# A change to a kernel

A Trainium2 kernel in raw Bass. Each change is traced through the code before it is run; then its result is given, and at the end why.

## The inputs

From the reference program:

~~~python
D_MODEL = 1024
BATCH = 1
SEQ = 256
DEPTH = 2
DEC_BATCH = 1
DEC_SEQ = 64
PAST_LEN = 512
CHUNK = 64
Q_BLOCK = 128
RET_HEADS = 4
RET_DK = D_MODEL // 16
RET_DV = 2 * RET_DK
DIFF_HEADS = 4
DIFF_DH = D_MODEL // 16
DIFF_DV = 2 * DIFF_DH
D_FF = ((8 * D_MODEL // 3 + 255) // 256) * 256
ROPE_THETA = 10000.0
EPS = 1e-6
N_SUB = 3
RET_QK_W = RET_HEADS * RET_DK
RET_V_W = RET_HEADS * RET_DV
DIFF_QK_W = DIFF_HEADS * 2 * DIFF_DH
DIFF_V_W = DIFF_HEADS * DIFF_DV
IN_SIZES = (RET_QK_W, RET_QK_W, RET_V_W, RET_V_W, DIFF_QK_W, DIFF_QK_W, DIFF_V_W)
D_IN = sum(IN_SIZES)
MIX_W = RET_V_W + DIFF_V_W
kernel_name = "hybrid_retention_diffattn_streaming_step"
_drawn_inputs = setup_inputs
def setup_inputs(seed: int = 0) -> dict:
    key = jax.random.key(seed)
    ks = jax.random.split(key, 20)
    f32 = jnp.float32
    nrm = lambda k, shp, s: jax.random.normal(k, shp, f32) * s
    return {
        "x_prompt": nrm(ks[0], (BATCH, SEQ, D_MODEL), 1.0),
        "x_sample": nrm(ks[1], (DEC_BATCH, DEC_SEQ, D_MODEL), 1.0),
        "cache_k": nrm(ks[2], (DEPTH, DEC_BATCH, PAST_LEN, DIFF_HEADS, 2, DIFF_DH), 1.0),
        "cache_v": nrm(ks[3], (DEPTH, DEC_BATCH, PAST_LEN, DIFF_HEADS, DIFF_DV), 1.0),
        "state_ret": nrm(ks[4], (DEPTH, DEC_BATCH, RET_HEADS, RET_DK, RET_DV), 0.5),
        "c_prompt": nrm(ks[5], (BATCH, D_MODEL), 1.0),
        "c_sample": nrm(ks[6], (DEC_BATCH, D_MODEL), 1.0),
        "w_ada": nrm(ks[7], (DEPTH, D_MODEL, N_SUB * 3 * D_MODEL), 0.5 * D_MODEL ** -0.5),
        "b_ada": nrm(ks[8], (DEPTH, N_SUB * 3 * D_MODEL), 0.01),
        "g_norm": 1.0 + nrm(ks[9], (DEPTH, N_SUB, D_MODEL), 0.01),
        "w_ff_up": nrm(ks[10], (DEPTH, 2, D_MODEL, 2 * D_FF), D_MODEL ** -0.5),
        "w_ff_down": nrm(ks[11], (DEPTH, 2, D_FF, D_MODEL), D_FF ** -0.5),
        "w_in": nrm(ks[12], (DEPTH, D_MODEL, D_IN), D_MODEL ** -0.5),
        "w_out": nrm(ks[13], (DEPTH, MIX_W, D_MODEL), MIX_W ** -0.5),
        "g_qk": 1.0 + nrm(ks[14], (DEPTH, 2, DIFF_DH), 0.01),
        "w_lambda": nrm(ks[15], (DEPTH, 4, DIFF_DH), 0.1),
        "g_sub": 1.0 + nrm(ks[16], (DEPTH, DIFF_DV), 0.01),
    }
def setup_inputs(seed=0):
    import zlib
    import numpy as np
    out = dict(_drawn_inputs(seed))
    spreads = {}
    factors = {'g_norm': 4.153, 'g_qk': 5.415, 'w_lambda': 8.0, 'g_sub': 23.549, 'cache_k': 8.0}
    for name, (base, spread) in spreads.items():
        noise = np.random.default_rng([zlib.crc32(name.encode()), seed]).standard_normal(out[name].shape)
        drawn = base * np.exp(spread * noise) if base else spread * noise
        out[name] = __import__('jax').numpy.asarray(drawn.astype(out[name].dtype))
    for name, factor in factors.items():
        out[name] = (out[name] * factor).astype(out[name].dtype)
    return out
~~~

## The kernel

This version passes the check below. Parts that the changes do not touch are left out, as marked.

~~~python
from contextlib import ExitStack, nullcontext
import concourse.bass as bass
from concourse import mybir
import numpy as np
F32 = mybir.dt.float32
F32R = mybir.dt.float32r
ALU = mybir.AluOpType
ACT = mybir.ActivationFunctionType
AX = mybir.AxisListType
P = 128
EPS = 1e-6
CHUNK = 64
# ... lines 13 to 15 left out
SEQ = 256
DEC = 64
TOK = SEQ + DEC
KB = D // P
D_FF = 2816
FB = D_FF // P
# ... lines 22 to 24 left out
ROWS = [P, P, DEC]
TILE0 = [0, P, SEQ]
GROUPS = [(0, SEQ), (SEQ, TOK)]
UP, DOWN, IN, OUT = FB, KB, 12, 4
S_UP1, S_DOWN1, S_IN, S_OUT = 0, UP, UP + DOWN, UP + DOWN + IN
S_UP2 = S_OUT + OUT
S_DOWN2 = S_UP2 + UP
STEPS = S_DOWN2 + DOWN
W_STD = 8 * P
W_DOWN = FB // 2 * P
W_POOL_UP, W_POOL_DOWN = 4 * P, W_DOWN - P
POOL_STEPS = UP + DOWN - 2
ADA_BLOCKS = 18
ADA_FIRST = 6
ADA_PE = 4
ADA_AHEAD = ADA_FIRST - ADA_PE
RQK, RV, RG, DQ, DK, DVAL = range(6)
# ... lines 42 to 47 stand in the diff
T_ALL = 2640
NEG = -1e30
def shape_tables():
    t = np.zeros((P, T_ALL), np.float32)
    t[:, T_ID:T_ID + P] = np.eye(P)
    ret_freq = (1.0 / (np.float32(10000.0) ** np.linspace(0.0, 1.0, 32, dtype=np.float32))).astype(np.float32)
    rope_freq = (1.0 / (np.float32(10000.0) ** (np.arange(0, 64, 2, dtype=np.float32) / 64))).astype(np.float32)
    g = np.log1p(-np.exp2(-5.0 - np.arange(HEADS)))
    for tile in range(3):
        pos = (np.arange(P) + (PAST if tile == 2 else tile * P)).astype(np.float32)
        a = (pos[:, None] * rope_freq[None, :]).astype(np.float64)
        t[:, T_DC + 64 * tile:T_DC + 64 * tile + 64] = np.concatenate([np.cos(a), np.cos(a)], 1)
        t[:, T_DS + 64 * tile:T_DS + 64 * tile + 64] = np.concatenate([-np.sin(a), np.sin(a)], 1)
        a = (pos[:, None] * ret_freq[None, :]).astype(np.float64)
        c = np.repeat(np.cos(a), 2, 1)
        s = np.stack([-np.sin(a), np.sin(a)], -1).reshape(P, 64)
        for part, f in enumerate((1.0, DH ** -0.5)):
# ... lines 65 to 83 left out
def encoder(nc, x_prompt, x_sample, cache_k, cache_v, state_ret, c_prompt, c_sample, w_ada, b_ada, g_norm,
# ... lines 85 to 101 left out
    with ExitStack() as ctx:
        def sb(name, shape, dt=F32):
            return ctx.enter_context(nc.sbuf_tensor(name, shape, dt))
        def sem(name):
            return ctx.enter_context(nc.semaphore(name))
# ... lines 107 to 111 left out
        h_hi = sb("h_hi", [P, KB, TOK], F32R)
        h_lo = sb("h_lo", [P, KB, TOK], F32R)
# ... lines 114 to 173 left out
        ps = ctx.enter_context(nc.psum_tensor("ps", [P, 8, 512], F32))
# ... lines 175 to 179 left out
        banks_free = sem("banks_free")
# ... lines 181 to 232 left out
        mix_turned, mix_hi, mix_lo = sem("mix_turned"), sem("mix_hi"), sem("mix_lo")
        y_turned, y_copied = sem("y_turned"), sem("y_copied")
        block = ctx.enter_context(nc.Block())
        def wait_apart(eng, which, value):
            eng.wait_ge(which, value)
            eng.sem_inc(passed, 1)
        def ada_plan(f):
            if f == 0:
                return [(6, 0), (8, 2)], (11, 5), [(12, 6), (13, 7), (14, 8), (15, 9)]
            return [(16, 10), (0, 12)], (3, 15), [(4, 16), (5, 17), None, None]
        def if_next(eng, l, b):
            return eng.If(l < DEPTH - 1) if b < ADA_FIRST else nullcontext()
        def half_cols(s):
            s %= STEPS
# ... lines 247 to 249 left out
        def pool_cols(s):
            s %= STEPS
# ... lines 252 to 271 left out
        @block.sync
        def _(sp):
# ... lines 274 to 279 left out
            def load(l, s, j, parts):
# ... lines 281 to 283 left out
                nn = l * (STEPS // 2) + s // 2 + j
# ... lines 285 to 302 left out
            def load_ffn(l, f, s0):
                bodies, last_up, downs = ada_plan(f)
# ... lines 305 to 310 left out
                def next_layer(v):
                    with sp.If(l < DEPTH - 1):
                        load(l, STEPS + v, 0, up_parts(DEPTH - 1, 0, v))
                def pair(block, load_next):
                    for v in range(2):
                        load_next(v)
                        if block:
                            with if_next(sp, l, block[0]):
                                load_ada(l, *block, 2 * v)
                                load_ada(l, *block, 2 * v + 1)
                pair(last_up, lambda v: load_down(l, f, s0 + UP + v, v, 0))
                with sp.Fori(0, 2) as j:
                    for v in range(2):
                        load_down(l, f, s0 + UP + 2 + v, 2 + v + 2 * j, j)
                        with if_next(sp, l, downs[0][0]):
                            load_ada(l, *downs[0], 2 * v, j)
                            load_ada(l, *downs[0], 2 * v + 1, j)
                pair(downs[2], lambda v: load_down(l, f, s0 + UP + 6 + v, 6 + v, 0))
                pair(downs[3], (lambda v: load_in(l, v)) if f == 0 else next_layer)
            def load_in(l, i):
                cb, kh = IN_ORDER[i // 2], i % 2
                load(l, S_IN + i, 0, [((hf * W_STD, (hf + 1) * W_STD, 2),
                                       in_d[l, :, 4 * kh + 2 * hf:4 * kh + 2 * hf + 2, cb * 512:cb * 512 + 512])
                                      for hf in range(2)])
# ... lines 335 to 339 left out
                    .then_inc(first_landed[q % 2], 16)
                load_ada(0, ADA_PE + q // 4, ADA_PE + q // 4 - ADA_FIRST, q % 4)
                if q in (3, 5):
                    load(0, S_UP1 + q // 5, 0, up_parts(0, 0, q // 5))
            with sp.Fori(0, DEPTH) as l:
                wait_apart(sp, param_used, l + 1)
                for dst, src in (
                        (param_rows[0:72, :], b_ada[l].rearrange("(r p) -> r p", p=P)),
                        (param_rows[72:96, :], g_norm[l].rearrange("s (k p) -> (s k) p", p=P)),
                        (lam_rows[:], w_lambda[l].rearrange("a b -> (a b)").partition_broadcast(P)),
                        (gqk_rows[:], g_qk[l].rearrange("a b -> (a b)").partition_broadcast(P)),
                        (gsub_rows[:], g_sub[l].partition_broadcast(P)),
                        (layer_c[:], layer_consts[l].partition_broadcast(P))):
                    sp.dma_start(dst, src).then_inc(param_landed, 16)
# ... lines 354 to 363 stand in the diff
                        sp.wait_ge(step_done, l * STEPS + S_OUT + 2)
                        sp.dma_start(state_in[0:DH], st_d[l]).then_inc(state_landed, 16)
                        sp.dma_start(cache_val, cv_d[l]).then_inc(values_landed, 16)
                    load(l, S_OUT + i, 0, [((hf * W_STD, (hf + 1) * W_STD, 4),
                                            out_d[l, :, 4 * hf:4 * hf + 4, i * 256:i * 256 + 256])
                                           for hf in range(2)])
                for i in range(2):
                    load_up(l, 1, S_UP2 + i, i, 0)
                load_ffn(l, 1, S_UP2)
        @block.tensor
        def _(pe):
            pe.sem_inc(step_done, 2)
            pe.wait_ge(const_landed, 48)
            pe.transpose(ps[:, 7, 0:16], c_rows[:], ident[0:16, 0:16]).then_inc(c_turned, 1)
# ... lines 378 to 394 left out
            def half_ready(l, s, j, hf):
                nn = l * (STEPS // 2) + s // 2 + j
# ... lines 397 to 400 left out
            def banks(l, s, j):
                nn = l * (STEPS // 2) + s // 2 + j
                pe.wait_ge(banks_free, 2 * nn + s % 2 + 1)
            def turn_acc(l, place, j=0):
                pe.wait_ge(acc_ready, ADA_AHEAD + l * ADA_BLOCKS + place + j + 1)
                for g in range(2):
                    for c in range(4):
                        mm = pe.transpose(ps[:, 4 + g, c * P:(c + 1) * P], ada_acc[:, g, c * P:(c + 1) * P], ident)
                mm.then_inc(acc_turned, 1)
            def up_step(l, s, j, between=None):
                u = s % 2
                banks(l, s, j)
                def block(hf, k):
                    o = hf * W_STD + k * P
                    return three(ps[:, 2 * u + hf, 0:TOK], w_hi[u][:, o:o + P], w_lo[u][:, o:o + P],
                                 h_hi[:, k, :], h_lo[:, k, :], k == 0, k == KB - 1)
                for hf in range(2):
                    if hf == 1 and between:
                        between()
                    half_ready(l, s, j, hf)
                    for k in range(KB):
                        mm = block(hf, k)
                mm.then_inc(step_done, 1)
            def first_up_steps(l, s):
                def heads(u, hf, k):
                    o, out = hf * W_STD + k * P, ps[:, 2 * u + hf, 0:TOK]
                    pe.matmul(out, w_hi[u][:, o:o + P], h_hi[:, k, :], start=(k == 0), stop=False)
                    pe.matmul(out, w_lo[u][:, o:o + P], h_hi[:, k, :], start=False, stop=False)
                def tails(u, hf, k):
                    o = hf * W_STD + k * P
                    return pe.matmul(ps[:, 2 * u + hf, 0:TOK], w_hi[u][:, o:o + P], h_lo[:, k, :],
# ... lines 432 to 449 left out
            def down_step(l, s, j, f, first, between=None):
                u = s % 2
                banks(l, s, j)
                for hf in range(2):
                    if hf == 1 and between:
                        between()
# ... lines 456 to 463 left out
            def ffn(l, f, s0):
                sq0 = KB + l * 3 * KB + (0 if f == 0 else 2 * KB)
                bodies, last_up, downs = ada_plan(f)
                def turn_next(block, j=0):
                    if block:
                        with if_next(pe, l, block[0]):
                            turn_acc(l, block[1], j)
                first_up_steps(l, s0)
                for v in range(2, 8):
                    up_step(l, s0 + v, 0, (lambda: turn_next(bodies[0])) if v == 4 else None)
                for v in range(4):
                    up_step(l, s0 + 8 + v, 0, (lambda: turn_next(bodies[0], 1)) if v == 0 else None)
                with pe.Fori(0, 2) as j:
                    for v in range(4):
                        up_step(l, s0 + 12 + v, 2 * j, (lambda: turn_next(bodies[1], j)) if v == 0 else None)
                for v in (UP - 2, UP - 1):
                    up_step(l, s0 + v, 0, (lambda: turn_next(bodies[1], 2)) if v == UP - 2 else None)
                d0 = s0 + UP
# ... lines 482 to 488 stand in the diff
                    wait_apart(pe, turn_copied, l * 16 + n - 1)
                for b in range(blocks):
                    mm = pe.transpose(ps[0:parts, 6 + n % 2, b * P:b * P + rows], src[0:rows, b * parts:(b + 1) * parts],
                                      ident[0:rows, 0:rows])
                mm.then_inc(turned, 1)
            def turn_nth(l, n):
                if n < 4:
                    pe.wait_ge(cache_landed, 16 * l + 16)
                    turn(l, n, scratch[:, n, :], P)
                elif n < 10:
                    t = (n - 4) % 3
                    wait_apart(pe, nat_ready, l * 9 + n - 3)
                    turn(l, n, (k_nat if n < 7 else q_nat)[:, t, :], ROWS[t])
                else:
# ... lines 503 to 515 stand in the diff
                    for kk in range(2):
                        k = 4 * kh + 2 * hf + kk
                        o = hf * W_STD + kk * 512
                        wh, wl = w_hi[s % 2][:, o:o + 512], w_lo[s % 2][:, o:o + 512]
                        outs = [(ps[0:ROWS[t], 3 * (cb % 2) + t, :], slice(TILE0[t], TILE0[t] + ROWS[t])) for t in range(3)]
                        if cb == 0:
                            pe.wait_ge(hh_ready, l * 3 * KB + KB + k + 1)
                        for out, tok in outs:
                            pe.matmul(out, h_hi[:, k, tok], wh, start=(k == 0), stop=False)
                            pe.matmul(out, h_hi[:, k, tok], wl, start=False, stop=False)
                        if cb == 0:
                            pe.wait_ge(hl_ready, l * 3 * KB + KB + k + 1)
                        for out, tok in outs:
                            mm = pe.matmul(out, h_lo[:, k, tok], wh, start=False, stop=(k == KB - 1))
                mm.then_inc(step_done, 1)
            def scores(l, qt, h, n):
# ... lines 532 to 536 left out
                for c in range(2):
                    cs = slice(c * DH, (c + 1) * DH)
                    q = q_t[cs, h, TILE0[qt]:TILE0[qt] + rows]
# ... lines 540 to 543 left out
            def own_scores(l, h, n):
                wait_apart(pe, exp_ready, l * 12 + n)
                for c in range(2):
                    cs = slice(c * DH, (c + 1) * DH)
# ... lines 548 to 550 left out
            def turn_probs(l, qt, h, n):
# ... lines 552 to 558 left out
                for i, (o, w, _) in enumerate(key_tiles(qt)):
# ... lines 560 to 562 left out
            def weigh(l, qt, h, n):
# ... lines 564 to 571 left out
                for i, (o, w, v) in enumerate(kt):
# ... lines 573 to 577 left out
            def ret_scores(l):
                wait_apart(pe, banks_free, l * STEPS + S_OUT)
                for h in range(HEADS):
                    if h == HEADS - 1:
                        wait_apart(pe, banks_free, l * STEPS + S_OUT + 2)
                    for j, (o, i0) in enumerate(((0, 0), (256, P))):
# ... lines 584 to 589 left out
            def retention(l):
# ... lines 591 to 593 left out
                for h in range(HEADS):
                    hv = slice(h * DV, (h + 1) * DV)
                    pe.matmul(ps[:, 0, hv], pa[:, h, 0:P], rv_nat[:, 0, hv], start=True, stop=True)
                    pe.matmul(ps[:, 1, hv], pa[:, h, P:SEQ], rv_nat[:, 0, hv], start=True, stop=False)
                    mm = pe.matmul(ps[:, 1, hv], pa[:, h, SEQ:SEQ + P], rv_nat[:, 1, hv], start=False, stop=True)
                mm.then_inc(ret_done, 1)
                for h in range(HEADS):
                    hv, hd = slice(h * DV, (h + 1) * DV), slice(h * DH, (h + 1) * DH)
                    pe.matmul(ps[0:DH, 6, hv], k_dec[:, 0, hd], rv_nat[:, 0, hv], start=True, stop=False)
                    pe.matmul(ps[0:DH, 6, hv], k_dec[:, 1, hd], rv_nat[:, 1, hv], start=False, stop=True)
                    mm = pe.matmul(ps[0:DH, 7, hv], k_dec[0:DEC, 2, hd], rv_nat[0:DEC, 2, hv], start=True, stop=True)
                mm.then_inc(state_done, 1)
            def retention_sample(l):
                wait_apart(pe, ret_out, l * 3 + 1)
                sa = att[:, 0, 1536:1792].rearrange("p (h n) -> p h n", h=HEADS)
                for h in range(HEADS):
                    hv = slice(h * DV, (h + 1) * DV)
# ... lines 611 to 619 stand in the diff
            def out_half(l, i, hf):
                s = S_OUT + i
                u = s % 2
                half_ready(l, s, 0, hf)
                for kk in range(4):
                    k = 4 * hf + kk
                    for m in range(2):
                        o = k * 256 + m * P
                        mm = three(ps[:, 2 * u + m, 0:TOK], w_hi[u][:, o:o + P], w_lo[u][:, o:o + P],
                                   h_hi[:, k, :], h_lo[:, k, :], k == 0, k == KB - 1)
                if hf == 1:
                    mm.then_inc(step_done, 1)
            pe.wait_ge(ones_ready, 1)
            pe.wait_ge(c_silu, 1)
            pe.wait_ge(x_copied, 1)
            groups_c = silu_c[:].rearrange("p (g k) -> p g k", g=2)
            for q in range(2 * ADA_PE):
# ... lines 637 to 644 left out
                mm.then_inc(first_used, 1)
                if q == 4:
                    pe.wait_ge(x_copied, 3)
                    turn_acc(0, -2)
            sum_squares(0)
            for b in range(ADA_PE):
                pe.wait_ge(rows_copied, b + 1)
                for c in range(4):
                    o = 256 + 2 * (4 * b + c)
                    mm = pe.transpose(ps[:, 3, o:o + 2], first_rows[:, b, c * P:(c + 1) * P], ident[0:2, 0:2])
            mm.then_inc(first_turned, 1)
            turn_acc(0, -1)
            with pe.Fori(0, DEPTH) as l:
                pe.wait_ge(param_landed, 96 * l + 96)
# ... lines 659 to 665 stand in the diff
                scores(l, *units[0], 0)
                pe.wait_ge(ret_decayed, l + 1)
                scores(l, *units[1], 1)
                retention(l)
                for n, (qt, h) in enumerate(units):
                    turn_probs(l, qt, h, n)
                    if n + 2 < 12 and n != 7:
                        scores(l, *units[n + 2], n + 2)
                    weigh(l, qt, h, n)
                    if n == 7:
                        scores(l, *units[n + 2], n + 2)
                    if 8 <= n + 2 < 12:
                        own_scores(l, units[n + 2][1], n + 2)
# ... lines 679 to 693 stand in the diff
                out_half(l, 1, 1)
                for i in range(2, OUT):
                    banks(l, S_OUT + i, 0)
                    for hf in range(2):
                        out_half(l, i, hf)
                sum_squares(KB + l * 3 * KB + KB)
                ffn(l, 1, S_UP2)
            pe.wait_ge(x_ready, DEPTH * 3 * KB)
            for t in range(3):
                for half in range(2):
                    for b in range(4):
                        mm = pe.transpose(ps[0:ROWS[t], 2 * t + half, b * P:(b + 1) * P],
                                          x[:, 4 * half + b, TILE0[t]:TILE0[t] + ROWS[t]], ident)
                mm.then_inc(y_turned, 1)
        @block.scalar
        def _(act):
# ... lines 710 to 712 left out
            for t in range(3):
                act.wait_ge(x_turned, t + 1)
                for half in range(2):
                    last = act.activation(x[:, 4 * half:4 * half + 4, TILE0[t]:TILE0[t] + ROWS[t]],
                                          ps[:, 2 * t + half, :].rearrange("p (b r) -> p b r", b=4)[:, :, 0:ROWS[t]],
                                          ACT.Copy)
                last.then_inc(x_copied, 1)
            act.wait_ge(x_copied, 3)
            def split(l, s, j=0):
                nn = l * (STEPS // 2) + s // 2 + j
# ... lines 723 to 725 left out
                for hf in range(2):
                    act.activation(w_hi[s % 2][:, hf * w:(hf + 1) * w], raw[s % 2][:, hf * w:(hf + 1) * w],
                                   ACT.Copy).then_inc(hi_ready, 1)
            def square(count, kb, u):
                act.activation(t_buf[:, u, :], block_of(x, kb), ACT.Square).then_inc(sq_ready, 1)
            for kb in range(KB):
# ... lines 732 to 734 left out
                if kb % 2:
                    act.wait_ge(first_used, kb + 1)
                    act.activation(first_rows[:, kb // 2, :], ps[0:2, kb // 2 % 2, :], ACT.Copy)\
# ... lines 738 to 740 left out
            def norm_heads(l, i):
                act.wait_ge(sq_used, ((l * 3 + i) + 1) * KB)
                act.activation(std[:], ps[:, 6, 0:TOK], ACT.Sqrt, bias=eps_col[:]).then_inc(std_ready, 1)
                for kb in range(KB):
                    act.wait_ge(hf_ready, (l * 3 + i) * KB + kb + 1)
                    act.activation(h_hi[:, kb, :], f_buf[:, kb % 2, :], ACT.Copy).then_inc(hh_ready, 1)
            def g_head(l, f, i, j=0):
                n = l * 2 * FB + f * FB + i + 2 * j
                act.wait_ge(gf_ready, n + 3)
                act.activation(block_of(g_hi, i + 2 * j), f_buf[:, i % 2, :], ACT.Copy).then_inc(gh_ready, 1)
            def ready_sqrt():
                act.activation(table_probe[:], eps_col[:], ACT.Sqrt)
            def silu_up(l, s, j, f, i):
                nn = l * (STEPS // 2) + s // 2 + j
# ... lines 755 to 782 left out
            def copy_turned(l, n, dst):
                act.wait_ge(turned, l * 16 + n + 1)
                parts, blocks, rows = dst.shape
                act.activation(dst, ps[0:parts, 6 + n % 2, 0:blocks * P].rearrange("p (b r) -> p b r", b=blocks)
                               [:, :, 0:rows], ACT.Copy).then_inc(turn_copied, 1)
            ready_sqrt()
            with act.Fori(0, DEPTH) as l:
# ... lines 790 to 794 left out
                for i in range(IN):
                    n, cb, b = l * STEPS + S_IN + i, i // 2, 3 * ((i // 2) % 2)
                    for m, (at_step, _) in enumerate(TURN_AT):
                        if at_step == i:
                            tile = m if m < 4 else (m - 4) % 3 if m < 10 else (m - 10) // 2
                            tok = slice(TILE0[tile], TILE0[tile] + ROWS[tile]) if m >= 4 else slice(m * P, (m + 1) * P)
                            copy_turned(l, m, cache_t[:, :, tok] if m < 4 else k_t[:, :, tok] if m < 7 else
                                        q_t[:, :, tok] if m < 10 else rqk_t[0:DH, 4 * (m % 2):4 * (m % 2) + 4, tok])
# ... lines 803 to 805 left out
                    kind = IN_ORDER[cb]
                    act.wait_ge(step_done, n + 3)
                    for t in range(3):
                        src = ps[0:ROWS[t], b + t, :]
                        if kind in (DQ, DK):
                            c = cb * 3 + t
# ... lines 812 to 814 left out
                        elif kind != RQK:
                            dst = {DVAL: v_nat, RV: rv_nat, RG: gate_nat}[kind]
                            act.activation(dst[0:ROWS[t], t, :], src, ACT.Silu if kind == RG else ACT.Copy)\
# ... lines 818 to 849 left out
                act.activation(state_out[0:DH, 0, :], ps[0:DH, 6, :], ACT.Copy).then_inc(state_copied, 1)
                for n in range(12):
# ... lines 852 to 857 left out
                    last = act.activation(probs_t[:, n % 2, 0:full * rows], ps[:, 6, 0:full * rows], ACT.Copy)
                    if qt == 2:
                        last = act.activation(probs_t[0:DEC, n % 2, full * rows:(full + 1) * rows],
                                              ps[0:DEC, 6, full * rows:(full + 1) * rows], ACT.Copy)
                    last.then_inc(p_copied, 1)
                    if n == 7:
                        diff_square(1)
                    if 0 < n < 11:
                        exps(n + 1)
                    if n == 3:
                        act.wait_ge(ret_done, l * 2 + 2)
                        act.wait_ge(ret_out, l * 3 + 1)
                        ret_square(2)
                    if n == 5:
# ... lines 872 to 883 stand in the diff
                        n = (l * 3 + 1) * KB + m
                        act.wait_ge(x_ready, n + 1)
                        act.wait_ge(sq_used, KB + n - 1)
                        act.activation(t_buf[:, m % 2, :], x[:, m, :], ACT.Square).then_inc(sq_ready, 1)
                norm_heads(l, 2)
                ffn(l, 1, S_UP2)
            for t in range(3):
                act.wait_ge(y_turned, t + 1)
                act.activation(x_nat[0:ROWS[t], t, :], ps[0:ROWS[t], 2 * t:2 * t + 2, :].rearrange("p a b -> p (a b)"),
                               ACT.Copy).then_inc(y_copied, 1)
        @block.vector
        def _(dve):
            dve.sem_inc(lo_ready, 4)
            dve.sem_inc(banks_free, 2)
# ... lines 898 to 904 left out
            def split(l, s, j=0):
                nn = l * (STEPS // 2) + s // 2 + j
                w = half_cols(s)
                for hf in range(2):
                    dve.wait_ge(hi_ready, 4 * nn + 2 * (s % 2) + hf + 1)
                    cols = slice(hf * w, (hf + 1) * w - hf * pool_cols(s))
                    dve.tensor_tensor(w_lo[s % 2][:, cols], raw[s % 2][:, cols], w_hi[s % 2][:, cols], ALU.subtract)\
                        .then_inc(lo_ready, 1)
            def ada_unit(l, place, u, j=0):
                dve.wait_ge(ada_landed[u], 16 * (ADA_AHEAD + l * ADA_BLOCKS + place + j) + 16)
                for kk in range(2):
                    k = 2 * u + kk
                    for g in range(2):
                        c = silu_c[:, 8 * g + k:8 * g + k + 1]
                        if k == 0:
                            last = dve.tensor_scalar(ada_acc[:, g, :], ada_raw[u][:, kk, :], c, None, ALU.mult)
                        else:
                            last = dve.scalar_tensor_tensor(ada_acc[:, g, :], ada_raw[u][:, kk, :], c,
                                                            ada_acc[:, g, :], ALU.mult, ALU.add)
                    if kk == 0:
                        dve.drain()
                last.then_inc(ada_used, 1)
                done = dve.drain()
                if u == 3:
                    done.then_inc(acc_ready, 1)
            def ada_reduce(l, b, place, j=0):
                dve.wait_ge(acc_turned, ADA_AHEAD + l * ADA_BLOCKS + place + j + 1)
                for g in range(2):
                    dve.tensor_reduce(mod[:, g, bass.ds((b + j) * 4, 4)],
                                      ps[:, 4 + g, :].rearrange("p (c k) -> p c k", c=4), AX.X, ALU.add)
            def finish_mod(m0, m1):
                dve.drain()
                for g in range(2):
                    dve.tensor_tensor(mod[:, g, m0:m1], mod[:, g, m0:m1], bias_t[:, m0:m1], ALU.add)
                dve.drain()
                for sub in range(3):
                    a = (sub * 3 + 1) * KB
                    if m0 <= a < m1:
                        for g in range(2):
                            dve.scalar_tensor_tensor(mod[:, g, a:a + KB], mod[:, g, a:a + KB], 1.0,
                                                     gain_t[:, sub * KB:(sub + 1) * KB], ALU.add, ALU.mult)
                    a += KB
                    if m0 <= a < m1 and sub != 1:
                        dve.tensor_scalar(mod[:, :, a:a + KB], mod[:, :, a:a + KB], 0.5, None, ALU.mult)
                dve.drain()
            def norm(l, i, sub):
# ... lines 951 to 953 left out
                for kb in range(KB):
# ... lines 955 to 958 left out
                    for g, (a, b) in enumerate(GROUPS):
# ... lines 960 to 964 left out
            def gate_up(l, s, j, f, i):
# ... lines 966 to 970 left out
                dve.drain().then_inc(banks_free, 1)
            def update(l, s, j, bank, sub, m, mj):
                kb = m + mj if not isinstance(mj, int) else m + mj
                for g, (a, b) in enumerate(GROUPS):
# ... lines 975 to 979 left out
            def down_evac(l, f, m, j=0):
                s = (S_DOWN1, S_DOWN2)[f] + m
                nn = l * (STEPS // 2) + s // 2 + j
                dve.wait_ge(step_done, 2 * nn + s % 2 + 3)
                update(l, s, j, 2 * (s % 2), 2 * f, m, 2 * j)
                dve.drain().then_inc(banks_free, 1)
            def ffn(l, f, s0):
                bodies, last_up, downs = ada_plan(f)
                def ada(block, units, j=0):
                    if block:
                        with if_next(dve, l, block[0]):
                            for u in units:
                                ada_unit(l, block[1], u, j)
                def reduce(block, j=0):
                    if block:
                        with if_next(dve, l, block[0]):
                            ada_reduce(l, *block, j)
                for block, n0, n in ((bodies[0], 0, 2), (bodies[1], 2, 3)):
                    with dve.Fori(0, n) as j:
                        for v in range(4):
                            i = 4 * n0 + v
                            ada(block, (v,), j)
                            gate_up(l, s0 + i, 2 * j, f, i)
                            split(l, s0 + i + 2, 2 * j)
                        reduce(block, j)
                    if f == 1 and n0 == 0:
                        finish_mod(64, 72)
                for i in (UP - 2, UP - 1):
                    ada(last_up, (2 * (i % 2), 2 * (i % 2) + 1))
                    gate_up(l, s0 + i, 0, f, i)
                    split(l, s0 + i + 2)
                reduce(last_up)
                with dve.Fori(0, 2) as j:
                    for u in range(2):
                        ada(downs[0], (2 * u, 2 * u + 1), j)
                        down_evac(l, f, u, j)
                        split(l, s0 + UP + u + 2, j)
# ... lines 1017 to 1032 stand in the diff
                dve.tensor_reduce(dst, sq.rearrange("p (n w) -> p n w", n=n), AX.X, ALU.add)
                dve.drain()
                dve.tensor_scalar(dst, dst, width * EPS, None, ALU.add).then_inc(var_ready, 1)
            def power_back(count, dst, factor=None):
                dve.wait_ge(pow_ready, count)
                if factor:
                    dve.tensor_scalar(dst, dst, factor, None, ALU.mult)
                    dve.drain()
            def rotate(dst, src, sin, cosed, interleaved, n):
                rows, blocks = dst.shape[0], dst.shape[1]
                if interleaved:
                    a, b = (lambda v: v[:, :, 0::2]), (lambda v: v[:, :, 1::2])
                else:
                    a, b = (lambda v: v[:, :, 0:32]), (lambda v: v[:, :, 32:64])
                dve.tensor_tensor(a(dst), b(src), a(sin), ALU.mult)
                dve.tensor_tensor(b(dst), a(src), b(sin), ALU.mult)
                dve.drain()
            for b in range(ADA_PE, ADA_FIRST):
                for u in range(4):
                    ada_unit(0, b - ADA_FIRST, u)
                    if b == ADA_PE + 1 and u in (1, 2):
                        split(0, u - 1)
                ada_reduce(0, b, b - ADA_FIRST)
# ... lines 1056 to 1058 left out
            with dve.Fori(0, DEPTH) as l:
# ... lines 1060 to 1062 left out
                finish_mod(0, 24)
# ... lines 1064 to 1071 left out
                for part in range(2):
                    for t in range(3):
                        g = gqk_rows[:, part, :]
                        dve.scalar_tensor_tensor(rope_c[:, part, t, :], tab[:, T_DC + 64 * t:T_DC + 64 * t + 64],
                                                 DH ** 0.5, g, ALU.mult, ALU.mult)
                        for o in range(2):
                            dve.scalar_tensor_tensor(rope_s[:, part, t, 32 * o:32 * o + 32],
                                                     tab[:, T_DS + 64 * t + 32 * o:T_DS + 64 * t + 32 * o + 32],
                                                     DH ** 0.5, g[:, 32 - 32 * o:64 - 32 * o], ALU.mult, ALU.mult)
                dve.wait_ge(lam_exp, l + 1)
                dve.tensor_tensor(lam_s[:, 4:5], lam_s[:, 3:4], lam_s[:, 2:3], ALU.subtract)
                dve.drain()
                dve.tensor_tensor(lam_s[:, 5:6], lam_s[:, 4:5], layer_c[:, 0:1], ALU.subtract)
                dve.drain()
# ... lines 1086 to 1095 stand in the diff
                    kind = IN_ORDER[cb]
                    dve.wait_ge(step_done, n + 3)
                    if kind in (DQ, DK):
                        def sums(t):
                            c, sm = cb * 3 + t, 32 + 8 * (t % 2)
                            dve.wait_ge(nat_sq, l * 6 + c + 1)
                            group_sums(small[0:ROWS[t], sm:sm + 8], nat_b[0:ROWS[t], c % 2, :], 8, DH)
                        dst, part = (q_nat, 0) if kind == DQ else (k_nat, 1)
                        sums(0)
                        for t in range(3):
                            rows, c, sm = ROWS[t], cb * 3 + t, 32 + 8 * (t % 2)
                            if t < 2:
                                sums(t + 1)
                            power_back(l * 12 + c + 1, small[0:rows, sm:sm + 8])
# ... lines 1110 to 1115 left out
                            else:
                                dve.drain().then_inc(banks_free, 1)
# ... lines 1118 to 1141 left out
                    if kind not in (DQ, DK):
                        dve.drain().then_inc(banks_free, 1)
# ... lines 1144 to 1165 left out
                def ret_scale(t):
                    rows = ROWS[t]
                    power_back(l * 12 + 7 + t, small[0:rows, 40:44], DV ** 0.5)
                    for h in range(HEADS):
                        hv = slice(h * DV, (h + 1) * DV)
# ... lines 1171 to 1178 left out
                def diff_scale(i):
                    qt = DIFF_TILES[i]
                    rows = ROWS[qt]
                    power_back(l * 12 + 10 + i, small[0:rows, 40:44])
                    for h in range(HEADS):
                        hv = slice(h * DV, (h + 1) * DV)
                        last = dve.scalar_tensor_tensor(q_nat[0:rows, qt, hv], ps[0:rows, DIFF_BANK[i], hv],
                                                        small[0:rows, 40 + h:41 + h], gsub_c[0:rows, :],
                                                        ALU.mult, ALU.mult)
                    last.then_inc(diff_out, 1)
# ... lines 1189 to 1209 left out
                for n in range(12):
# ... lines 1211 to 1230 left out
                    if n == 0:
                        dve.wait_ge(state_done, l + 1)
                        for hh in range(HEADS):
                            hv = slice(hh * DV, (hh + 1) * DV)
# ... lines 1235 to 1240 left out
                        dve.drain()
                        ret_sums(1)
                    if n == 2:
                        ret_scale(1)
                    if n == 3:
                        ret_sums(2)
                    if n == 4:
                        ret_scale(2)
                    if n == 5:
                        diff_sums(0)
                    if n == 6:
                        diff_scale(0)
                        dve.drain()
                    if n == 7:
# ... lines 1255 to 1268 stand in the diff
                    for m in range(2):
                        update(l, s, 0, 2 * (s % 2) + m, 1, 2 * i + m, 0)
                    dve.drain().then_inc(banks_free, 1)
                    split(l, s + 2)
                norm(l, 2, 2)
                ffn(l, 1, S_UP2)
        @block.gpsimd
        def _(pool):
            pool.sem_inc(g_ready, 2)
            pool.sem_inc(pool_lo_ready, POOL_STEPS)
            pool.memset(minus_half[:], -0.5).then_inc(minus_half_ready, 1)
            pool.wait_ge(minus_half_ready, 1)
            def norm_tails(l, i):
                for kb in range(KB):
                    pool.wait_ge(hh_ready, (l * 3 + i) * KB + kb + 1)
                    pool.tensor_tensor(h_lo[:, kb, :], f_buf[:, kb % 2, :], h_hi[:, kb, :], ALU.subtract)\
                        .then_inc(hl_ready, 1)
            def split(l, s, j=0):
                nn = l * (STEPS // 2) + s // 2 + j
                w = half_cols(s)
                pool.wait_ge(hi_ready, 4 * nn + 2 * (s % 2) + 2)
                cols = slice(2 * w - pool_cols(s), 2 * w)
                pool.tensor_tensor(w_lo[s % 2][:, cols], raw[s % 2][:, cols], w_hi[s % 2][:, cols], ALU.subtract)\
                    .then_inc(pool_lo_ready, 1)
            def g_tail(l, f, i, j=0):
                pool.wait_ge(gh_ready, l * 2 * FB + f * FB + i + 2 * j + 1)
                pool.tensor_tensor(block_of(g_lo, i + 2 * j), f_buf[:, i % 2, :], block_of(g_hi, i + 2 * j), ALU.subtract)\
# ... lines 1296 to 1321 left out
            with pool.Fori(0, DEPTH) as l:
# ... lines 1323 to 1325 left out
                for c in range(6):
                    t, part = c % 3, (1, 0)[c // 3]
                    rows = ROWS[t]
                    if t == 0:
                        power(l, c, slice(32, 40), rows)
                    if t < 2:
                        power(l, c + 1, slice(40, 48) if t == 0 else slice(32, 40), ROWS[t + 1])
# ... lines 1333 to 1341 left out
                for t in range(3):
                    kd, vd = (kp_d, vp_d) if t < 2 else (ks_d, vs_d)
                    r = slice(t * P, (t + 1) * P) if t < 2 else slice(0, DEC)
                    store(kd[l, r, :], k_nat[0:ROWS[t], t, :], out_landed)
                    store(vd[l, r, :], v_nat[0:ROWS[t], t, :], out_landed)
                for n in range(6):
# ... lines 1348 to 1351 left out
                    power(l, 6 + n, slice(40, 44), ROWS[n] if n < 3 else ROWS[DIFF_TILES[n - 3]])
# ... lines 1353 to 1367 left out
def kernel(**inputs):
# ... lines 1369 to 1377 left out
    for i, shape in enumerate(_OUTS):
# ... lines 1379 to 1382 left out
~~~

## The check

Each version is built for the chip and then run in the instruction-level simulator with its race detector on. The run must end, and the outputs must be finite and agree with the reference within bounds. A version can fail by a data race, a semaphore race, a deadlock, NaN or inf, wrong values, a read of memory that it has not written, or a refusal by the build. The simulator fills memory that was never written with NaN and refuses most reads of bytes that still belong to an earlier tile.

## Change 1, to the kernel above

~~~diff
--- before.py
+++ after.py
@@ -42,6 +42,8 @@
 IN_ORDER = [DK, DQ, DVAL, RQK, RG, RV]
 TURN_AT = [(2, 0), (2, 1), (3, 0), (3, 1), (4, 1), (5, 0), (5, 1), (6, 1), (7, 0), (7, 1),
            (9, 0), (9, 1), (10, 0), (10, 1), (11, 0), (11, 1)]
+MIX_ORDER = [(0, 0), (1, 0), (2, 0), (0, 1), (1, 1), (2, 1)]
+MIX_BANK = [0, 1, 4, 2, 3, 5]
 T_ID, T_DC, T_DS, T_RC, T_RS = 0, 128, 320, 512, 896
 T_MASK, T_RET, T_QDEC, T_KDEC = 1280, 1344, 2368, 2624
 T_LAYER = 2636
@@ -354,10 +356,12 @@
                 with sp.If(l < 1):
                     sp.dma_start(tab[:, T_DC:], tables[:, T_DC:]).then_inc(const_landed, 16)
                 load_ffn(l, 0, S_UP1)
+                for i in (2, 3):
+                    load_in(l, i)
                 wait_apart(sp, acc_turned, ADA_AHEAD + l * ADA_BLOCKS + 10)
                 sp.wait_ge(step_done, l * STEPS + S_IN + 2)
                 sp.dma_start(scratch, ck_d[l]).then_inc(cache_landed, 16)
-                for i in range(2, IN):
+                for i in range(4, IN):
                     load_in(l, i)
                 for i in range(OUT):
                     if i == 2:
@@ -482,7 +486,6 @@
                 for m in range(KB):
                     last = last_up if m == 0 else downs[m // 2 - 1]
                     down_step(l, d0 + m, 0, f, m == 0, (lambda: turn_next(last)) if m % 2 == 0 else None)
-                turn_next(downs[3])
                 sum_squares(sq0)
             def turn(l, n, src, rows, parts=P, blocks=4, bank=None):
                 if n >= 2:
@@ -503,13 +506,15 @@
                     t, part = (n - 10) // 2, n % 2
                     wait_apart(pe, nat_ready, l * 9 + 7 + t)
                     turn(l, n, rqk_nat[:, t, part * 256:(part + 1) * 256], ROWS[t], DH)
-            def in_step(l, i, turns):
+            def in_step(l, i, turns, between=None):
                 s, cb, kh = S_IN + i, i // 2, i % 2
                 if cb == 0:
                     banks(l, s, 0)
                 elif kh == 0:
-                    wait_apart(pe, banks_free, l * STEPS + s)
+                    wait_apart(pe, banks_free, l * STEPS + s + (cb == 1))
                 for hf in range(2):
+                    if hf == 1 and between:
+                        between()
                     if turns[hf] is not None:
                         turn_nth(l, turns[hf])
                     half_ready(l, s, 0, hf)
@@ -611,9 +616,10 @@
                     pe.matmul(ps[0:DEC, 0, hv], sa[0:DEC, h, :], rv_nat[0:DEC, 2, hv], start=True, stop=False)
                     mm = pe.matmul(ps[0:DEC, 0, hv], q_dec[0:DH, h, :], state_in[0:DH, h, :], start=False, stop=True)
                 mm.then_inc(ret_done, 1)
-            def mix_turn(l, t, half):
+            def mix_turn(l, m):
+                t, half = MIX_ORDER[m]
                 for b in range(4):
-                    mm = pe.transpose(ps[:, 2 * t + half, b * P:b * P + ROWS[t]],
+                    mm = pe.transpose(ps[:, MIX_BANK[m], b * P:b * P + ROWS[t]],
                                       (gate_nat, q_nat)[half][0:ROWS[t], t, b * P:(b + 1) * P],
                                       ident[0:ROWS[t], 0:ROWS[t]])
                 mm.then_inc(mix_turned, 1)
@@ -659,7 +665,8 @@
                 pe.transpose(ps[:, 7, 0:96], param_rows[:], ident[0:96, 0:96]).then_inc(param_turned, 1)
                 ffn(l, 0, S_UP1)
                 for i in range(IN):
-                    in_step(l, i, [TURN_AT.index((i, hf)) if (i, hf) in TURN_AT else None for hf in range(2)])
+                    in_step(l, i, [TURN_AT.index((i, hf)) if (i, hf) in TURN_AT else None for hf in range(2)],
+                            (lambda: turn_acc(l, ada_plan(0)[2][3][1])) if i == 1 else None)
                 pe.wait_ge(turn_copied, l * 16 + 16)
                 ret_scores(l)
                 units = [(qt, h) for qt in DIFF_TILES for h in range(HEADS)]
@@ -679,15 +686,15 @@
                     if n == 2:
                         retention_sample(l)
                 wait_apart(pe, exp_ready, l * 12 + 12)
-                for t in range(3):
-                    for half in range(2 if t < 2 else 1):
-                        mix_turn(l, t, half)
+                for m in range(5):
+                    mix_turn(l, m)
                 banks(l, S_OUT, 0)
                 banks(l, S_OUT + 1, 0)
-                wait_apart(pe, mix_lo, l * 6 + 5)
+                wait_apart(pe, mix_lo, l * 6 + 3)
                 out_half(l, 0, 0)
                 wait_apart(pe, diff_out, l * 3 + 3)
-                mix_turn(l, 2, 1)
+                mix_turn(l, 5)
+                wait_apart(pe, mix_lo, l * 6 + 5)
                 out_half(l, 1, 0)
                 wait_apart(pe, mix_lo, l * 6 + 6)
                 out_half(l, 0, 1)
@@ -872,12 +879,11 @@
                         diff_square(0)
                 diff_square(2)
                 ready_sqrt()
-                for t in range(3):
-                    for half in range(2):
-                        act.wait_ge(mix_turned, l * 6 + 2 * t + half + 1)
-                        act.activation(h_hi[:, 4 * half:4 * half + 4, TILE0[t]:TILE0[t] + ROWS[t]],
-                                       ps[:, 2 * t + half, :].rearrange("p (b r) -> p b r", b=4)[:, :, 0:ROWS[t]],
-                                       ACT.Copy).then_inc(mix_hi, 1)
+                for m, (t, half) in enumerate(MIX_ORDER):
+                    act.wait_ge(mix_turned, l * 6 + m + 1)
+                    act.activation(h_hi[:, 4 * half:4 * half + 4, TILE0[t]:TILE0[t] + ROWS[t]],
+                                   ps[:, MIX_BANK[m], :].rearrange("p (b r) -> p b r", b=4)[:, :, 0:ROWS[t]],
+                                   ACT.Copy).then_inc(mix_hi, 1)
                 for i in range(OUT):
                     split(l, S_OUT + i + 2)
                     for m in (2 * i, 2 * i + 1):
@@ -1017,16 +1023,16 @@
                     reduce(downs[0], j)
                 for m in range(4, KB):
                     block = downs[m // 2]
-                    ada(block, (2 * (m % 2), 2 * (m % 2) + 1))
+                    ada(block, (2 * (m % 2), 2 * (m % 2) + 1) if m < 7 else (2,))
                     down_evac(l, f, m)
+                    if f == 0 and m == 5:
+                        finish_mod(24, 48)
                     if m < 7:
                         with dve.If(l < DEPTH - 1) if f == 1 and m == 6 else nullcontext():
                             split(l, s0 + UP + m + 2)
-                    if m % 2:
+                    if m == 5:
                         reduce(block)
-                if f == 0:
-                    finish_mod(24, 64)
-                else:
+                if f == 1:
                     with dve.If(l < DEPTH - 1):
                         split(l, STEPS + 1)
             def group_sums(dst, sq, n, width):
@@ -1086,10 +1092,15 @@
                 dve.drain().then_inc(param_used, 1)
                 ffn(l, 0, S_UP1)
                 norm(l, 1, 1)
+                last_b, last_place = ada_plan(0)[2][3]
+                ada_unit(l, last_place, 3)
                 for i in range(IN):
                     n, cb, b = l * STEPS + S_IN + i, i // 2, 3 * ((i // 2) % 2)
                     if i not in (2, 4):
                         split(l, S_IN + i + 2)
+                    if i == 0:
+                        ada_reduce(l, last_b, last_place)
+                        finish_mod(48, 64)
                     if i % 2 == 0:
                         dve.drain().then_inc(banks_free, 1)
                         continue
@@ -1255,14 +1266,14 @@
                         diff_scale(1)
                         dve.drain()
                 diff_sums(2)
-                diff_scale(2)
-                for t in range(3):
-                    for half in range(2):
-                        dve.wait_ge(mix_hi, l * 6 + 2 * t + half + 1)
-                        tok = slice(TILE0[t], TILE0[t] + ROWS[t])
-                        dve.tensor_tensor(h_lo[:, 4 * half:4 * half + 4, tok],
-                                          ps[:, 2 * t + half, :].rearrange("p (b r) -> p b r", b=4)[:, :, 0:ROWS[t]],
-                                          h_hi[:, 4 * half:4 * half + 4, tok], ALU.subtract).then_inc(mix_lo, 1)
+                for m, (t, half) in enumerate(MIX_ORDER):
+                    if m == 3:
+                        diff_scale(2)
+                    dve.wait_ge(mix_hi, l * 6 + m + 1)
+                    tok = slice(TILE0[t], TILE0[t] + ROWS[t])
+                    dve.tensor_tensor(h_lo[:, 4 * half:4 * half + 4, tok],
+                                      ps[:, MIX_BANK[m], :].rearrange("p (b r) -> p b r", b=4)[:, :, 0:ROWS[t]],
+                                      h_hi[:, 4 * half:4 * half + 4, tok], ALU.subtract).then_inc(mix_lo, 1)
                 for i in range(OUT):
                     s = S_OUT + i
                     dve.wait_ge(step_done, l * STEPS + s + 3)
~~~

### Trace

1. Hunks in diff order.
 - Constants: `MIX_ORDER` and `MIX_BANK` are added.
 - SP: `load_in` 2 and 3 move ahead of the `acc_turned` wait and the `scratch` load.
 - PE `ffn`: `turn_next(downs[3])` is removed.
 - PE `in_step`: gains `between`; the `banks_free` wait rises by one for cb 1.
 - PE `mix_turn`: takes m, with banks from `MIX_BANK`.
 - PE in loop: `turn_acc(l, 9)` runs at i=1, banks 4 and 5.
 - PE tail: `mix_lo` waits become 3, 5, 6.
 - ACT mix loop: new order and banks.
 - DVE down loop: unit 3 of block (15, 9) and its reduce leave; `finish_mod(24, 48)` moves to m=5.
 - DVE in loop: `ada_unit(l, 9, 3)`, then at i=0 `ada_reduce(15)` and `finish_mod(48, 64)`.
 - DVE mix loop: `diff_scale(2)` now sits before m=3.

2. Units of block (15, 9). At m=6 the argument is (0,1) and at m=7 it is (2,); unit 3 follows `norm(l, 1, 1)`. The order 0,1,2,3 is kept, so `ada_used` still rises in the same sequence. `ada_raw[3]` is loaded by `pair(downs[3], ...)` at v=1, `load_ada(l, *block, 2 * v + 1)`, before SP goes on to `load_in(2)`. Unit 2 ends in `dve.drain()`, so unit 3 reads a settled `ada_acc`. For f=1, `downs[2]` and `downs[3]` are None, and `ada` and `reduce` skip them.

3. Count on `acc_ready`. Two early blocks plus 18 a layer; the tenth block of a layer (place 9) brings it to 2+18l+10. `turn_acc` waits for `ADA_AHEAD + l * ADA_BLOCKS + 9 + 0 + 1`, the same number. `ada_reduce` waits for `acc_turned` at that number too, and so does SP's `+ 10`.

4. Does the removed `turn_next` leave place 8 unturned? At m=6 `last` is `downs[6 // 2 - 1]`, which is `downs[2]`, place 8. That turn remains; DVE's reduce of it at m=5 waits for it, and units of place 9 come only after that.

5. Columns of `mod`. Block b gives 4b to 4b+3. Blocks 6 to 11 (24..47) are reduced by `reduce(last_up)`, before m=5. `finish_mod(24, 48)`: a=32 gets the gain; column 40 is excluded by `sub != 1`. `finish_mod(48, 64)`: a=56 gets the gain; a=64 is out of range. Columns 24..39 are complete before `norm(l, 1, 1)`. Columns 40..47 are complete before the OUT updates. Columns 48..63 are complete in the in loop, before `norm(l, 2, 2)`. Blocks 12 to 14 are reduced before that, and `finish_mod` opens with a drain, which the Trainium skill requires in some form because program order on VectorE does not make a same-engine read after write safe.

6. Banks 4 and 5 at in_step 1. cb 0 uses banks 0..2; turns start at (2, 0) in banks 6 and 7. Can cb 1, in banks 3..5, overwrite what DVE is still reducing? `banks_free` is 2+STEPS·l+S_IN after the down steps; i=0 makes it +3. The wait at i=2 is `l * STEPS + s + (cb == 1)` = STEPS·l+S_IN+3. Its meeting increment is on the drain after `ada_reduce` and `finish_mod`. Without the added one the wait would have passed early; with it the collision is closed. cb 2 at i=4 still waits for S_IN+4, reached only after i=1's evacuation of banks 0..2.

7. Is there a cycle? DVE at i=0 does `split(S_IN+2)`, which needs `hi_ready`, hence raw from `load_in(2)`. Under the old SP order that load would sit behind `acc_turned`; now it comes before. ACT needs step S_IN done to reuse `w_hi[0]`, and in_step 0 waits for nothing of this block. DVE then waits for `acc_turned`, made in in_step 1 after its first half. That half needs the split of S_IN+1; its DVE call is not among the printed lines, and the lines between `norm(l, 1, 1)` and the loop show that the diff does not move it. `acc_ready` comes from unit 3, ahead of the loop on DVE. SP's `load_in(3)` needs the S_IN+1 buffer freed, which does not need i=2. No cycle appears.

8. `scratch` and what it overlays: the declaration is left out. SP still waits for place 9's `acc_turned`, which follows every unit and the transpose reads of `ada_acc`. PE waits for `cache_landed` in `turn_nth`; SP issues that load after in_step 1's transposes, so PE's wait at (2, 0) can be met. `load_in(4)` follows, needing only the S_IN+2 splits.

9. Mix turns. m=0..4 use banks 0,1,4,2,3 and m=5 uses bank 5: the same set before and after the `diff_out` wait as the old `2 * t + half`. Sources for the first five are `gate_nat` for three tiles and `q_nat` for tiles 0 and 1, again the same set behind the same `exp_ready` wait. ACT and DVE both loop over `MIX_ORDER` and index `MIX_BANK[m]`, with thresholds m+1 on `mix_turned` and `mix_hi`, so writer and readers agree. For t=2 only 64 columns per block are read, as written.

10. Is `mix_lo` 3 enough for `out_half(l, 0, 0)`? It writes banks 0 and 1 (S_OUT=42, u=0) and reads k 0..3 for all tokens. m=0,1,2 are half 0 of tiles 0,1,2, held in banks 0,1,4. DVE's third increment follows `mix_hi` 3, so ACT's reads are past as well. Data and banks are covered. ACT and DVE meanwhile fill k 4..7, disjoint.

11. `out_half(l, 1, 0)` writes banks 2 and 3, held by m=3 and m=4. The added `wait_apart(pe, mix_lo, l * 6 + 5)` stands before it. `out_half(l, 0, 1)` reads k 4..7 after `mix_lo` 6. `out_half(l, 1, 1)` comes later.

12. `diff_scale(2)` before m=3: does PE or DVE wait in a ring? DVE needs `mix_hi` 1..3, from turns 0..2, which PE issues without `diff_out` 3. ACT's `diff_square(2)` precedes its mix loop. Then `diff_out` 3 releases `mix_turn(l, 5)`, and DVE waits for `mix_hi` 4 and 5 from turns already issued. Bank 5's turn follows `diff_out`. The value of `DIFF_BANK[2]` is left out; turns before and after that wait use unchanged banks.

13. Extra `passed` increments: one more per layer on PE. No printed line waits on `passed`. Operands keep their engines: DVE and ACT read PSUM, one PSUM input per VectorE instruction.

14. Weighing. The riskiest new access is `turn_acc` into banks 4 and 5 within in_step 1 with cb 1 close behind. It is closed by `l * STEPS + s + (cb == 1)`. The possible deadlock around SP is closed by moving `load_in` 2 and 3 forward. What remains open is unseen overlays. The forecast is a pass.

Verdict before the run: it passes the check (chance of passing: 88 in 100).

### Result

The version passed the check.

## Why change 1 passed

A near version failed with a data race:

~~~text
PsumBankConflict: PSUM bank conflict (core 0): PE WRITE(ps) and the earlier Activation READ(ps) both use PSUM bank 1, partitions 0-31, and nothing orders them: the earlier instruction is Activation instruction #271 and engine PE is only synchronized with Activation instructions through #270.
Prior Instruction I-8133 : ACT Activation wait:S[mix_turned]>=R[Activation_tmp_8130] out=[dt.float32r@h_hi_set+1280:[[2560, 128], [320, 4], [1, 128]]] in=[dt.float32@ps_set+512:[[4096, 128], [1, 512]], 0, 1, 0] func=ActivationFunctionType.Copy  update:S[mix_hi]++1
[cut]
~~~

From that version to this one (the hunks that bear on the fault; one other is left out):

~~~diff
--- before.py
+++ after.py
@@ -44,4 +44,5 @@
            (9, 0), (9, 1), (10, 0), (10, 1), (11, 0), (11, 1)]
 MIX_ORDER = [(0, 0), (1, 0), (2, 0), (0, 1), (1, 1), (2, 1)]
+MIX_BANK = [0, 1, 4, 2, 3, 5]
 T_ID, T_DC, T_DS, T_RC, T_RS = 0, 128, 320, 512, 896
 T_MASK, T_RET, T_QDEC, T_KDEC = 1280, 1344, 2368, 2624
@@ -616,7 +617,8 @@
                     mm = pe.matmul(ps[0:DEC, 0, hv], q_dec[0:DH, h, :], state_in[0:DH, h, :], start=False, stop=True)
                 mm.then_inc(ret_done, 1)
-            def mix_turn(l, t, half):
+            def mix_turn(l, m):
+                t, half = MIX_ORDER[m]
                 for b in range(4):
-                    mm = pe.transpose(ps[:, 2 * t + half, b * P:b * P + ROWS[t]],
+                    mm = pe.transpose(ps[:, MIX_BANK[m], b * P:b * P + ROWS[t]],
                                       (gate_nat, q_nat)[half][0:ROWS[t], t, b * P:(b + 1) * P],
                                       ident[0:ROWS[t], 0:ROWS[t]])
@@ -692,5 +694,6 @@
                 out_half(l, 0, 0)
                 wait_apart(pe, diff_out, l * 3 + 3)
-                mix_turn(l, *MIX_ORDER[5])
+                mix_turn(l, 5)
+                wait_apart(pe, mix_lo, l * 6 + 5)
                 out_half(l, 1, 0)
                 wait_apart(pe, mix_lo, l * 6 + 6)
@@ -880,5 +883,5 @@
                     act.wait_ge(mix_turned, l * 6 + m + 1)
                     act.activation(h_hi[:, 4 * half:4 * half + 4, TILE0[t]:TILE0[t] + ROWS[t]],
-                                   ps[:, 2 * t + half, :].rearrange("p (b r) -> p b r", b=4)[:, :, 0:ROWS[t]],
+                                   ps[:, MIX_BANK[m], :].rearrange("p (b r) -> p b r", b=4)[:, :, 0:ROWS[t]],
                                    ACT.Copy).then_inc(mix_hi, 1)
                 for i in range(OUT):
@@ -1270,5 +1273,5 @@
                     tok = slice(TILE0[t], TILE0[t] + ROWS[t])
                     dve.tensor_tensor(h_lo[:, 4 * half:4 * half + 4, tok],
-                                      ps[:, 2 * t + half, :].rearrange("p (b r) -> p b r", b=4)[:, :, 0:ROWS[t]],
+                                      ps[:, MIX_BANK[m], :].rearrange("p (b r) -> p b r", b=4)[:, :, 0:ROWS[t]],
                                       h_hi[:, 4 * half:4 * half + 4, tok], ALU.subtract).then_inc(mix_lo, 1)
                 for i in range(OUT):
~~~

The easiest place to break is `out_half(l, 0, 0)`, now released at `l * 6 + 3`. It starts accumulating in banks 0 and 1 while three halves are still unsplit. `MIX_BANK = [0, 1, 4, 2, 3, 5]` keeps it right: turns m=0, 1, 2 sit in banks 0, 1, 4, so the third `mix_lo` means ACT and DVE have finished with banks 0 and 1. `out_half(l, 1, 0)` writes banks 2 and 3, held by m=3 and 4, and the added `mix_lo, l * 6 + 5` stands before it.

The near version kept `2 * t + half`, which in `MIX_ORDER` gives banks 0, 2, 4, 1, 3, 5. Bank 1 then held m=3, tile 0 half 1. The message's ACT read of bank 1 writes at `h_hi_set+1280`, which is 4·320, so k starts at 4 with tokens from 0: exactly that turn. The PE write is likely `out_half(l, 0, 0)`, since the message's PE line is cut. The near version also lacked the `mix_lo` 5 wait before `out_half(l, 1, 0)`. Its bank 2 held m=1, which the third `mix_lo` covers, but its bank 3 held m=4, which that count does not cover; the message shown does not name bank 3.

The deciding rule, in the message and on the PSUM page, is that two engines on one bank and quadrant must be ordered. By that page such a collision is an error on the chip; not run there.

The trace in hindsight. The forecast was right. Steps 10 and 11 decided it: they matched the banks each `out_half` writes against the turns whose `mix_lo` had arrived, which is the near version's fault. Step 14 is false in "The possible deadlock around SP is closed by moving `load_in` 2 and 3 forward": under the old order nothing printed forms a ring, because `acc_turned` needs unit 3, which precedes `split(S_IN+2)` on DVE, and in_step 1's first half, which does not need that split. The load would only come later. Step 7's `split` of S_IN+1 rested on left-out lines, as did the `scratch` overlay in step 8 and `DIFF_BANK[2]` in step 12; the pass shows no fault there in the simulator.

To carry over. When a wait threshold is lowered and the producing order is permuted, list for each count which PSUM banks have been drained by then, and compare them with the banks the next matmuls write, not only with the operands they read.
